# A change to a kernel

A Trainium2 kernel in raw Bass for eight cores. Each change is traced through the code before it is run; then its result is given, and at the end why.

## The inputs

From the reference program:

~~~python
D_MODEL = 1024
BATCH = 8
SEQ = 4096
DEPTH = 2
DEC_BATCH = 2
DEC_SEQ = 16384
MIX_WIDTH = D_MODEL
ATT_WIDTH = MIX_WIDTH // 2
MLSTM_WIDTH = MIX_WIDTH - ATT_WIDTH
ATT_HEADS = 4
ATT_VDIM = ATT_WIDTH // ATT_HEADS
ATT_QKDIM = ATT_VDIM // 2
MLSTM_HEADS = 4
MLSTM_DH = MLSTM_WIDTH // MLSTM_HEADS
N_GATES = 4 * MLSTM_HEADS
CONV_W = 5
FFN_HIDDEN = ((8 * D_MODEL + 3 * 256 - 1) // (3 * 256)) * 256
Q_BLOCK = 128
CHUNK = 128
EPS = 1e-6
ATT_QK_COLS = ATT_HEADS * 2 * ATT_QKDIM
IN_COLS = 2 * ATT_QK_COLS + ATT_WIDTH + 4 * MLSTM_WIDTH + N_GATES
SPLIT_POINTS = (
    ATT_QK_COLS,
    2 * ATT_QK_COLS,
    2 * ATT_QK_COLS + ATT_WIDTH,
    2 * ATT_QK_COLS + ATT_WIDTH + 2 * MLSTM_WIDTH,
    2 * ATT_QK_COLS + ATT_WIDTH + 3 * MLSTM_WIDTH,
    2 * ATT_QK_COLS + ATT_WIDTH + 4 * MLSTM_WIDTH,
)
def setup_inputs(seed: int = 0) -> dict:
    key = jax.random.key(seed)
    ks = jax.random.split(key, 16)
    f32 = jnp.float32
    def nrm(k, shape, s):
        return s * jax.random.normal(k, shape, f32)
    x_prompt = jax.random.normal(ks[0], (BATCH, SEQ, D_MODEL), f32)
    x_sample = jax.random.normal(ks[1], (DEC_BATCH, DEC_SEQ, D_MODEL), f32)
    norm1_w = 1.0 + nrm(ks[2], (DEPTH, D_MODEL), 0.01)
    w_in = nrm(ks[3], (DEPTH, D_MODEL, IN_COLS), D_MODEL ** -0.5)
    f_base = jnp.linspace(3.0, 6.0, MLSTM_HEADS, dtype=f32)
    b_gate = jnp.concatenate(
        [nrm(ks[4], (DEPTH, 2 * MLSTM_HEADS), 0.1),
         jnp.concatenate([f_base, f_base])[None, :] + nrm(ks[5], (DEPTH, 2 * MLSTM_HEADS), 0.1)],
        axis=-1)
    conv_w = nrm(ks[6], (DEPTH, CONV_W, 2 * MLSTM_WIDTH), CONV_W ** -0.5)
    conv_b = nrm(ks[7], (DEPTH, 2 * MLSTM_WIDTH), 0.01)
    lam = nrm(ks[8], (DEPTH, 4, ATT_QKDIM), 0.1)
    att_norm_w = 1.0 + nrm(ks[9], (DEPTH, ATT_VDIM), 0.01)
    mlstm_norm_w = 1.0 + nrm(ks[10], (DEPTH, MLSTM_HEADS, MLSTM_DH), 0.01)
    w_out = nrm(ks[11], (DEPTH, MIX_WIDTH, D_MODEL), MIX_WIDTH ** -0.5)
    norm2_w = 1.0 + nrm(ks[12], (DEPTH, D_MODEL), 0.01)
    w_ffn_in = nrm(ks[13], (DEPTH, D_MODEL, 2 * FFN_HIDDEN), D_MODEL ** -0.5)
    w_ffn_out = nrm(ks[14], (DEPTH, FFN_HIDDEN, D_MODEL), FFN_HIDDEN ** -0.5)
    final_norm_w = 1.0 + nrm(ks[15], (D_MODEL,), 0.01)
    return {"x_prompt": x_prompt, "x_sample": x_sample, "norm1_w": norm1_w, "w_in": w_in,
            "b_gate": b_gate, "conv_w": conv_w, "conv_b": conv_b, "lam": lam,
            "att_norm_w": att_norm_w, "mlstm_norm_w": mlstm_norm_w, "w_out": w_out,
            "norm2_w": norm2_w, "w_ffn_in": w_ffn_in, "w_ffn_out": w_ffn_out,
            "final_norm_w": final_norm_w}
~~~

## The kernel

This version passes the check below. Parts that the changes do not touch are left out, as marked.

~~~python
import math
from contextlib import ExitStack
import numpy as np
import ml_dtypes
import concourse.bass as bass
import concourse.mybir as mybir
from concourse.bass_utils import run_bass_kernel_spmd
F32 = mybir.dt.float32
BF16 = mybir.dt.bfloat16
AF = mybir.ActivationFunctionType
ALU = mybir.AluOpType
AX = mybir.AxisListType
D = 1024
FF = 2816
EPS = 1e-6
# ... lines 16 to 21 left out
class Prog:
# ... lines 23 to 34 left out
    def add(self, eng, fn, r=(), w=(), dma=False):
        deps = set(self.pending[eng])
        self.pending[eng] = set()
        for b in r:
            t = self.lastw.get(b)
            if t is not None:
                deps.add(t)
        for b in w:
            t = self.lastw.get(b)
            if t is not None:
                deps.add(t)
            for e2, i2 in self.rd_e.get(b, {}).items():
                deps.add(('e', e2, i2))
            for t2 in self.rd_d.get(b, ()):
                deps.add(t2)
        idx = len(self.ops[eng])
        if dma:
            n = self.ndma[eng]
            self.ndma[eng] += 1
            tok = ('d', eng, n)
            if n >= NSLOT:
                deps.add(('d', eng, n - NSLOT))
        else:
            tok = ('e', eng, idx)
        deps = {t for t in deps
                if not (t[0] == 'e' and t[1] == eng and not dma and (eng == 'pe' or not SAME_SYNC))}
        for b in r:
            if dma:
                self.rd_d.setdefault(b, []).append(tok)
            else:
                self.rd_e.setdefault(b, {})[eng] = idx
        for b in w:
            self.lastw[b] = tok
            self.rd_e[b] = {}
            self.rd_d[b] = []
        self.ops[eng].append([fn, deps, tok, False])
        return tok
# ... lines 72 to 86 left out
    def emit(self, block):
# ... lines 88 to 93 left out
        last = {e: 0 for e in self.engs}
# ... lines 95 to 106 left out
        def run(e, eo):
# ... lines 108 to 122 left out
            if e == 'sp':
                for q in ('sp', 'pool'):
                    n = self.ndma[q]
                    for k in range(max(0, n - NSLOT), n):
                        kk, s, v = semval(('d', q, k))
                        if waited.get(kk, 0) < v:
                            eo.wait_ge(s, v)
                            waited[kk] = v
                for q in self.engs:
                    if q != 'sp' and last[q] > 0:
                        eo.wait_ge(self.esem[q], last[q])
        @block.tensor
        def _(eo):
            run('pe', eo)
        @block.scalar
        def _(eo):
            run('act', eo)
        @block.vector
        def _(eo):
            run('dve', eo)
        @block.gpsimd
        def _(eo):
            run('pool', eo)
        @block.sync
        def _(eo):
            run('sp', eo)
def build(seq_lens, dbg=False, att_full=False, nlayers=2):
# ... lines 150 to 184 left out
    for si_, S_ in enumerate(seq_lens):
        o_ = _Scr()
        sfx = "_%d" % si_
        o_.qT = dscr("s_qT" + sfx, [4, 128, S_], BF16)
        o_.kT = dscr("s_kT" + sfx, [4, 128, S_], BF16)
        o_.Vx = dscr("s_Vx" + sfx, [S_, 4, 129], BF16)
        o_.MVx = dscr("s_MVx" + sfx, [S_, 4, 129], BF16)
        o_.MO = dscr("s_MO" + sfx, [S_, 512], F32)
        o_.CB = dscr("s_CB" + sfx, [S_ // 128, 128, 516], BF16)
        o_.mqT = dscr("s_mqT" + sfx, [512, S_], BF16)
        o_.mkT = dscr("s_mkT" + sfx, [512, S_], BF16)
        o_.mixT = dscr("s_mixT" + sfx, [1024, S_], BF16)
        o_.X1 = dscr("s_X1" + sfx, [S_, D], F32)
        SCS.append(o_)
    cur = [SCS[0]]
    with ExitStack() as st:
        P = Prog(nc, st)
        arena = st.enter_context(nc.sbuf_tensor("arena", [128, ACOLS], F32))
        psq = st.enter_context(nc.psum_tensor("psq", [128, 4, 512], F32))
        ps = [psq[:, i, :] for i in range(4)] + \
             [st.enter_context(nc.psum_tensor("ps%d" % i, [128, 512], F32))[:, :] for i in range(4, 8)]
        block = st.enter_context(nc.Block())
        def V(off, n, dt=F32, pat=None, **kw):
            ap = arena[:, off:off + n]
            if dt is BF16:
                ap = ap.bitcast(BF16)
            if pat:
                ap = ap.rearrange(pat, **kw)
            return ap
        def psb(i):
# ... lines 215 to 220 stand in the diff
            P.add('pe', lambda e: e.transpose(out, in_, ident), r, w)
        def act(out, in_, func, r=(), w=(), **kw):
            P.add('act', lambda e: e.activation(out=out, in_=in_, func=func, **kw), r, w)
        def cp(eng, out, in_, r=(), w=()):
            if eng == 'act':
                P.add('act', lambda e: e.copy(out=out, in_=in_), r, w)
            else:
                P.add(eng, lambda e: e.tensor_copy(out=out, in_=in_), r, w)
        def ts(eng, out, in0, s1, s2, op0, op1=None, r=(), w=()):
            if op1 is None:
                P.add(eng, lambda e: e.tensor_scalar(out=out, in0=in0, scalar1=s1, scalar2=None, op0=op0), r, w)
            else:
                P.add(eng, lambda e: e.tensor_scalar(out=out, in0=in0, scalar1=s1, scalar2=s2, op0=op0, op1=op1), r, w)
        def tt(eng, out, in0, in1, op, r=(), w=()):
            P.add(eng, lambda e: e.tensor_tensor(out=out, in0=in0, in1=in1, op=op), r, w)
        def stt(eng, out, in0, scalar, in1, op0, op1, r=(), w=()):
            P.add(eng, lambda e: e.scalar_tensor_tensor(out=out, in0=in0, scalar=scalar, in1=in1, op0=op0, op1=op1), r, w)
        def gather(out, src, i, w):
# ... lines 239 to 247 stand in the diff
        nw2 = V(o, 16); o += 16
        cwt = V(o, 80); o += 80
        cbt = V(o, 16); o += 16
        fnwb = V(o, 1024); o += 1024
        bgb = V(o, 32); o += 32
        nlam = V(o, 8); o += 8
        zer = V(o, 8, BF16); o += 8
        gidx = V(o, seq_lens[1] // 128).bitcast(mybir.dt.int32); o += seq_lens[1] // 128
        qmk = V(o, 4); o += 4
        PH3 = o
        cf = V(o, 1536); o += 1536
        lamb = V(o, 512); o += 512
        anwb = V(o, 256); o += 256
        mnwb = V(o, 1024); o += 1024
        assert o <= PH
# ... lines 263 to 271 left out
        ident_b = cbf[:, 0:128]
# ... lines 273 to 294 left out
        P.barrier()
# ... lines 296 to 304 left out
        P.barrier()
        def phase1(l, jobs):
# ... lines 307 to 311 left out
            xt = [V(b + i * 4096, 4096, F32, "p (s d) -> p s d", s=4) for i in range(2)]; b += 8192
            xn = [V(b + i * 512, 512, BF16) for i in range(2)]; b += 1024
            hT = [V(b + i * 2048, 2048, BF16, "p (c t) -> p c t", c=8) for i in range(2)]; b += 4096
            junk = V(b, 512, BF16); b += 512
            smv = V(b, 16); b += 16
# ... lines 317 to 329 left out
            for S, xin, scr, rot in jobs:
                for s_ in range(S // 512):
                    work.append((S, xin, scr, rot, s_))
# ... lines 333 to 339 stand in the diff
                cnt['ev'] += 1
                return 'dve' if cnt['ev'] % 3 == 0 else 'act'
            def loadx(w):
                S, xin, scr, rot, s_ = work[w]
                xb = w % 2
                if rot:
                    for sub in range(4):
                        gather(xt[xb][:, sub, :], xin, s_ * 4 + sub, ['xt%d' % xb])
                else:
                    dma('sp', xt[xb], xin[s_ * 512:(s_ + 1) * 512, :].rearrange("(s p) d -> p s d", p=128), w=['xt%d' % xb])
            def normA(w, nsub=4):
                xb = w % 2
                xk = 'xt%d' % xb
# ... lines 353 to 376 stand in the diff
                S, xin, scr, rot, s_ = work[w]
                n = S // 512
                nown = QS // 512 if rot else n
                p, q = w % 3, (w - 1) % 3
                lo = 0 if s_ <= nown else 4
                keys = [('pb', p, k) for k in range(lo, 8)]
                seam = rot and s_ * 512 % QS == 0
                mk = qmk[:, s_ * 512 // QS:s_ * 512 // QS + 1] if seam else 1.0
                if s_ > 0:
                    pk_ = [('pb', q, k) for k in range(lo, 8)]
                    ts('dve', PB[q][:, lo:8, 514:516], PB[p][:, lo:8, 2:4], mk, None, ALU.mult, r=keys, w=[('hr', q)])
# ... lines 388 to 400 left out
            def conv(w, blk):
                a = cnt['acc'] % 3
                cnt['acc'] += 1
                c0 = (l * 8 + blk) * 5
                p = w % 3
                rk = [('pb', p, blk), ('hl', p), ('hr', p)]
                ts('dve', acc[a], PB[p][:, blk, 0:512], cwt[:, c0:c0 + 1], None, ALU.mult, r=rk, w=[('acc', a)])
                for k in range(1, 5):
                    stt('dve', acc[a], PB[p][:, blk, k:k + 512], cwt[:, c0 + k:c0 + k + 1], acc[a], ALU.mult, ALU.add,
                        r=rk + [('acc', a)], w=[('acc', a)])
                silus.append((w, blk, a))
                if len(silus) > 1:
                    silu(*silus.pop(0))
            def silu(w, blk, a):
                S, xin, scr, rot, s_ = work[w]
                t0 = s_ * 512
                oi = cnt['ob'] % 3
# ... lines 418 to 437 left out
            def mains(w, cv):
                S, xin, scr, rot, s_ = work[w]
                xb = w % 2
                t0 = s_ * 512
                own = s_ < (QS // 512 if rot else S // 512)
                edge = rot and s_ == QS // 512
                hk = [('hT', xb, sub) for sub in range(4)]
                p = w % 3
                sq_ = 'pool' if w == 0 else 'sp'
                def wk(c0, n):
                    if w > 0:
# ... lines 449 to 458 stand in the diff
                    cp(evac_eng(), PB[p][:, blk, 2:2 + nt], ps[bk][:, 0:nt], r=[('ps', bk)], w=[('pb', p, blk)])
                halo(w)
                if w + 1 < NW:
                    normA(w + 1)
                for cb_ in range(0 if own else 4, 8):
                    bk = group(w, cb_ * 128, 128, wk, True, hk=hk)
                    fi = cnt['fo'] % 4
                    cnt['fo'] += 1
                    eng = evac_eng()
                    if cb_ < 4:
                        cp(eng, fo[fi], ps[bk][:, :], r=[('ps', bk)], w=[('fo', fi)])
                        dma(sq_, scr.qT[cb_, :, t0:t0 + 512], fo[fi], r=[('fo', fi)])
                    else:
                        if eng == 'act':
                            act(fo[fi], ps[bk][:, :], AF.Copy, r=[('ps', bk)], w=[('fo', fi)], scale=0.125)
                        else:
                            ts('dve', fo[fi], ps[bk][:, :], 0.125, None, ALU.mult, r=[('ps', bk)], w=[('fo', fi)])
# ... lines 476 to 486 stand in the diff
                        bk = group(w, col0, 512, wk, False, sub=sub, hk=hk)
                        src = ps[bk][:, :]
                        if which == 'av':
                            cp(evac_eng(), vt[i2][:, :, 0:128], src.rearrange("p (h e) -> p h e", h=4),
                               r=[('ps', bk), ('vt1', i2)], w=[('vt', i2)])
                            dma(sq_, scr.Vx[tk:tk + 128, :, :], vt[i2], r=[('vt', i2)])
                        elif which == 'mv':
                            cp(evac_eng(), mvt[i2][:, :, 0:128], src.rearrange("p (h e) -> p h e", h=4),
                               r=[('ps', bk), ('mvt1', i2)], w=[('mvt', i2)])
                            dma(sq_, scr.MVx[tk:tk + 128, :, :], mvt[i2], r=[('mvt', i2)])
                            conv_some(1)
                        else:
                            act(og[i2], src, AF.Tanh, r=[('ps', bk)], w=[('og', i2)], scale=0.5)
                            stt('dve', mot, og[i2], 1.0, mnwb[:, l * 512:(l + 1) * 512], ALU.add, ALU.mult,
                                r=[('og', i2)], w=['mot'])
                            dma(sq_, scr.MO[tk:tk + 128, :], mot, r=['mot'])
# ... lines 503 to 510 stand in the diff
                own = s_ < (QS // 512 if rot else S // 512)
                return [(w, blk) for blk in (range(8) if own else range(4, 8))]
            def prehalo(w):
                normA(w, 1)
                normX(w, 0)
                normT(w, 0, hTm, 'hTm')
# ... lines 517 to 525 left out
            def weights(c0, n):
                last_ = max(([6, 7, 8, 9, 10, 11, 0, 1, 2, 3, 4, 5, 12, 13, 14, 15].index(sl)
                             for sl in range(c0 // 225, (c0 + n - 1) // 225 + 1)))
                while wtodo and len(wdone) < last_ + 2:
# ... lines 530 to 532 left out
                    sk = 'stg%d' % i
                    dma('sp', stg[i], wv[:, :, sl * 225:(sl + 1) * 225], w=[sk])
                    for ch in range(8):
                        o_, i_ = Wb[:, ch, sl * 225:(sl + 1) * 225], stg[i][:, ch, :]
# ... lines 537 to 552 left out
            for i in range(2):
                P.add('dve', lambda e, a=vt[i][:, :, 128:129]: e.memset(a, 1.0), [], [('vt1', i)])
                P.add('dve', lambda e, a=mvt[i][:, :, 128:129]: e.memset(a, 1.0), [], [('mvt1', i)])
            for sub in range(4):
                normX(0, sub)
                normT(0, sub, *hdst(0, sub))
# ... lines 559 to 570 stand in the diff
        def key_tiles(h, qt, NKT, rot):
            if att_full:
                return list(range(NKT))
            dmin = 40.0 / SLOPES[h]
            if rot:
                lo = int(math.floor((qt * 512 - dmin) / 128.0))
                hi = int(math.floor((qt * 512 + 511 + dmin) / 128.0))
                return sorted({k % NKT for k in range(lo, hi + 1)})
            lo = max(0, int(math.floor((qt * 512 - dmin) / 128.0)))
            hi = min(NKT - 1, int(math.floor((qt * 512 + 511 + dmin) / 128.0)))
            return list(range(lo, hi + 1))
        def phase_att(l, jobs):
            SM = max(S for S, _, _ in jobs)
            b = PH
            NKM = SM // 128
            kTs = V(b, SM, BF16, "p (m t) -> p m t", m=2); b += SM
            Vs = V(b, (NKM * 129 + 1) // 2, BF16)[:, 0:NKM * 129].rearrange("p (k e) -> p k e", k=NKM); b += (NKM * 129 + 1) // 2
# ... lines 588 to 594 stand in the diff
            ot = [V(b + i * 256, 256, BF16) for i in range(2)]; b += 512
            sm = V(b, 32); b += 32
            gen = mlstm_gen(l, b, jobs)
            accreg = [(4 + (a // 3), (a % 3) * 129) for a in range(8)]
            KCH = min([2048] + [S for S, _, _ in jobs])
            tiles = [(j, h, qt) for j, (S, rot, _) in enumerate(jobs) for h in range(4)
                     for qt in range((QS if rot else S) // 512)]
            kt_of = [key_tiles(h, qt, jobs[j][0] // 128, jobs[j][1]) for j, h, qt in tiles]
            first_use, last_use = {}, {}
            for n, (j, h, qt) in enumerate(tiles):
# ... lines 605 to 608 left out
            def load_k(j, h, ch):
                c0 = ch * KCH
                S, rot, scr = jobs[j]
# ... lines 612 to 615 left out
            def load_v(j, h, ch):
                c0 = ch * KCH
                S, rot, scr = jobs[j]
# ... lines 619 to 625 left out
            def load_q(n):
                j, h, qt = tiles[n]
                S, rot, scr = jobs[j]
                t0 = qt * 512
# ... lines 630 to 641 left out
            def stageA(g):
                n, i, kt, _ = steps[g]
                j, h, qt = tiles[n]
# ... lines 645 to 670 left out
            def stageB(g):
                b0 = (g % 2) * 2
                act(pT2[g % 3], psq[:, b0:b0 + 2, :], AF.Exp, r=[('ps', b0), ('ps', b0 + 1)],
                    w=[('pT', g % 3, 0), ('pT', g % 3, 1)])
            def stageC(g):
                n, i, kt, cnt = steps[g]
                for m in range(2):
                    for sub in range(4):
                        bk, c0 = accreg[m * 4 + sub]
                        a_ = m * 4 + sub
# ... lines 681 to 720 stand in the diff
            load_q(0)
            for hc in loads_at.get(-1, []):
# ... lines 723 to 726 left out
            for g in range(NS):
                n, i, kt, cnt = steps[g]
                stageB(g)
                if g + 2 < NS:
                    stageA(g + 2)
                stageC(g)
# ... lines 733 to 749 stand in the diff
        def mlstm_gen(l, b, jobs, dry=False):
            if dry:
                for S, rot, scr in jobs:
                    NC = S // 128
                    NCO = QS // 128 if rot else NC
                    for _ in range(7 + 3 * (NC - 1) + 8 * NCO + 3 * (NC - NCO) + 2):
                        yield
                return
            NCM = max(S for S, _, _ in jobs) // 128
            def A(n, dt=F32, pat=None, **kw):
                nonlocal b
                v = V(b, n, dt, pat, **kw)
                b += n
                return v
            def A2(n, dt=F32, pat=None, **kw):
                return [A(n, dt, pat, **kw) for _ in range(2)]
            EXM = [[A(NCM * 4) for _ in range(4)] for _ in range(2)]
            qc = A2(256, BF16, "p (h t) -> p h t", h=4)
            kc = A2(256, BF16, "p (h t) -> p h t", h=4)
            vx = A2(258, BF16, "p (h e) -> p h e", h=4)
            mo = A2(512, F32, "p (h e) -> p h e", h=4)
            cbl = A2(258, BF16, "p (h e) -> p h e", h=4)
            vs1 = A2(258, BF16, "p (h e) -> p h e", h=4)
            smk = A2(256, BF16, "p (h j) -> p h j", h=4)
# ... lines 774 to 780 stand in the diff
            memb = A(256, BF16, "p (h e) -> p h e", h=4)
            mstf = A(1024)
            mst = mstf.bitcast(BF16).rearrange("p (h t) -> p h t", h=4)
# ... lines 784 to 790 stand in the diff
            for S, rot, scr in jobs:
                NC = S // 128
                NCO = QS // 128 if rot else NC
                G = scr.Gs
                EX = [[EXM[d][k][:, 0:NC * 4].rearrange("p (c h) -> p c h", h=4) for k in range(4)] for d in range(2)]
                lf = [lfm[d][:, 0:NC * 4].rearrange("p (c h) -> p c h", h=4) for d in range(2)]
                for d in range(2):
                    fg = G[:, :, 8 + 4 * d:12 + 4 * d]
                    lk = 'm_mst'
                    stt('dve', lf[d], fg, -1.0, fg, ALU.mult, ALU.max, r=[], w=[lk])
                    act(lf[d], lf[d], AF.Exp, r=[lk], w=[lk], scale=-1.0)
# ... lines 802 to 804 left out
                for d in range(2):
                    ig = G[:, :, 4 * d:4 * d + 4]
                    lk = 'm_mst'
                    xk = [('m_ex', d, k) for k in range(4)]
# ... lines 809 to 818 left out
                    for k in range(4):
                        act(EX[d][k], EX[d][k], AF.Exp, r=[xk[k]], w=[xk[k]])
                for d in (1, 0):
# ... lines 822 to 825 left out
                    P.add('pool', lambda e, d=d: e.memset(Cst[d], 0.0), [], ck)
                    if d == 0 and not rot:
                        P.add('pool', lambda e: e.memset(Cb[0], 0.0), [], [('m_Cb', 0)])
                    x = [('m_ex', d, k) for k in range(4)]
# ... lines 830 to 846 stand in the diff
                            mm(pk[:, i * 129:(i + 1) * 129], kk[:, h, :], vx[bi][:, h, :], True, True,
                               r=['m_kk', ('m_vx', bi)], w=[B7])
                        for i in range(2):
                            h = half * 2 + i
# ... lines 851 to 865 stand in the diff
                    load(0)
                    for ii, c in enumerate(order):
                        bi = ii % 2
# ... lines 869 to 871 left out
                        if rot and c % NCO == (0 if d == 0 else NCO - 1):
                            k_ = (c // NCO + d) % 4
                            ts('dve', Cst[d], Cst[d], qmk[:, k_:k_ + 1], None, ALU.mult, r=ck, w=ck)
                            if own and d == 0:
                                cp('pool', Cb[0], Cst[0], r=ck, w=[('m_Cb', 0)])
# ... lines 877 to 908 left out
                        for e_ in range(2):
                            cs, csk = (Cb[0], ('m_Cb', 0)) if e_ == 0 else (cbl[bi], ('m_cbl', bi))
                            for half in range(2):
# ... lines 912 to 925 left out
                                if e_ == 1 and half == 1:
                                    for f_ in range(2):
                                        stt('dve', dd[:, 4 * f_:4 * f_ + 4].unsqueeze(2), nd[f_][:, :, 128:129], -1.0,
                                            nd[f_][:, :, 128:129], ALU.mult, ALU.max,
                                            r=[('m_nd', f_, 0), ('m_nd', f_, 1)], w=[('m_dd', f_)])
                                    ts('dve', dd[:, 0:8], dd[:, 0:8], 1.0, None, ALU.max,
                                       r=[('m_dd', 0), ('m_dd', 1)], w=[('m_dd', 0), ('m_dd', 1)])
                                    P.add('dve', lambda e: e.reciprocal(out=dd[:, 8:16], in_=dd[:, 0:8]),
                                          [('m_dd', 0), ('m_dd', 1)], ['m_rd'])
                                    for f_ in range(2):
                                        tt('pool', hh[f_], nd[f_][:, :, 0:128], bc(dd[:, 8 + 4 * f_:12 + 4 * f_], 128), ALU.mult,
                                           r=[('m_nd', f_, 0), ('m_nd', f_, 1), 'm_rd'], w=[('m_hh', f_)])
                                yield
                        kstage(bi, c)
# ... lines 940 to 958 stand in the diff
            Wo = V(b, 4096, BF16, "p (c n) -> p c n", c=8); b += 4096
            W1 = V(b, 22528, BF16, "p (c n) -> p c n", c=8); b += 22528
            W2 = V(b, 11264, BF16, "p (c n) -> p c n", c=22); b += 11264
            sb0 = b
            xt, mx, hT = [], [], []
            for i in range(2):
                xt.append(V(b, 2048, F32, "p (s d) -> p s d", s=2)); b += 2048
                mx.append(V(b, 1024, BF16, "p (c t) -> p c t", c=8)); b += 1024
                hT.append(V(b, 1024, BF16, "p (c t) -> p c t", c=8)); b += 1024
            aT = V(b, 2816, BF16, "p (c t) -> p c t", c=22); b += 2816
            xn = [V(b + i * 512, 512, BF16) for i in range(2)]; b += 1024
            sg = [V(b + i * 256, 256) for i in range(3)]; b += 768
            smv = V(b, 16); b += 16
# ... lines 972 to 991 left out
            def weights(upto):
                while nit[0] < min(upto, len(items)):
                    src, dst, c0, n0, nch, wd, sc, key, sl = items[nit[0]]
                    i = nit[0] % 4
                    nit[0] += 1
                    sk = stgk[i]
                    st_ = stgv[i].rearrange("p (c n) -> p c n", c=nch)
                    dma('sp', st_, src, w=sk)
                    for q in range(1024 // 256):
                        ch, hf = q * 256 // wd, q * 256 % wd
                        o_ = dst[:, c0 + ch, n0 + hf:n0 + hf + 256]
                        i_ = st_[:, ch, hf:hf + 256]
                        eng = 'pool' if (nit[0] * 4 + q) % 3 == 0 else 'dve'
                        kk_ = (key, c0 + ch, (n0 + hf) // 256)
                        if sc is None:
                            cp(eng, o_, i_, r=sk, w=[kk_])
                        else:
                            ts(eng, o_, i_, sc[:, l * 8 + c0 + ch:l * 8 + c0 + ch + 1], None, ALU.mult, r=sk, w=[kk_])
            def wkey(key, ch, col0, n):
# ... lines 1011 to 1017 stand in the diff
            for S, xin, xout, final, scr_, rot in jobs:
                for it in range((QS if rot else S) // 256):
                    work.append((it, xin, xout, final, scr_, rot))
            def load(w):
                it, xin, xout, final, scr_, rot = work[w]
                p, t0 = w % 2, it * 256
                if rot:
                    for sub in range(2):
                        gather(xt[p][:, sub, :], xin, it * 2 + sub, [('xt', p, sub, 0), ('xt', p, sub, 1)])
# ... lines 1027 to 1030 left out
            def outproj(w):
                p = w % 2
                for sub in range(2):
                    for n in range(2):
# ... lines 1035 to 1037 left out
                               ch == 0, ch == 7, r=[('mx', p)] + (
                                   wkey('Wo', ch, n * 512, 512) if w == 0 else []), w=[('ps', bk)])
                        tt('dve', xt[p][:, sub, n * 512:(n + 1) * 512], xt[p][:, sub, n * 512:(n + 1) * 512], ps[bk][:, :],
# ... lines 1041 to 1052 stand in the diff
                    sumsq(p, sub, 4 * p + sub)
                rstd(4 * p, ('rs', p))
                for sub in range(2):
                    ts('dve', xn[sub], xt[p][:, sub, :], smv[:, 4 * p + sub:4 * p + sub + 1], None, ALU.mult,
# ... lines 1057 to 1069 stand in the diff
                bk = nbank()
                for half in range(2):
                    for ch in range(8):
                        mm(ps[bk][:, half * 256:half * 256 + 256], W1[:, ch, half * FF + j * 128:half * FF + (j + 1) * 128],
                           hT[p][:, ch, :], ch == 0, ch == 7, r=hk + (wkey(('W1', half * FF), ch, half * FF + j * 128, 128) if w == 0 else []),
                           w=[('ps', bk)])
                act(sg[j % 3], ps[bk][:, 0:256], AF.Silu, r=[('ps', bk)], w=[('sg', j % 3)])
                tt('dve', aT[:, j, :], sg[j % 3], ps[bk][:, 256:512], ALU.mult, r=[('sg', j % 3), ('ps', bk)],
                   w=[('aT', j)])
            def down(w, sub, n):
# ... lines 1080 to 1085 left out
                tt('dve', xt[p][:, sub, n * 512:(n + 1) * 512], xt[p][:, sub, n * 512:(n + 1) * 512], ps[bk][:, :],
                   ALU.add, r=[('ps', bk), ('xt', p, sub, n)], w=[('xt', p, sub, n)])
            def finish(w):
                it, xin, xout, final, scr_, rot = work[w]
                p, t0 = w % 2, it * 256
# ... lines 1091 to 1099 stand in the diff
                    for sub in range(2):
                        stt('dve', xt[p][:, sub, :], xt[p][:, sub, :], smv[:, 8 + sub:9 + sub], fnwb, ALU.mult, ALU.mult,
                            r=[('xt', p, sub, 0), ('xt', p, sub, 1), ('rsf', 0), ('ss', 8), ('ss', 9)],
                            w=[('xt', p, sub, 0), ('xt', p, sub, 1)])
                dma('pool', xout[t0:t0 + 256, :].rearrange("(s p) d -> p s d", p=128), xt[p],
                    r=[('xt', p, sub, n) for sub in range(2) for n in range(2)])
            NW = len(work)
# ... lines 1107 to 1110 left out
            trans(0)
            for w in range(NW):
                if 0 < w < NW - 1:
                    load(w + 1)
                for j in range(10):
                    if w == 0:
                        weights(8 + (j // 4 + 1) * 8 + 3)
                    up(w, j)
# ... lines 1119 to 1124 stand in the diff
                    up(w, j)
                if w == 0 and NW > 1:
                    load(1)
# ... lines 1128 to 1135 stand in the diff
                    trans(1)
                finish(w)
            P.barrier()
        for l in range(nlayers):
# ... lines 1140 to 1142 left out
            if l > 0:
                load_aux()
                P.barrier()
# ... lines 1146 to 1168 left out
    for s, sg in enumerate((1.0, -1.0)):
# ... lines 1170 to 1188 left out
    for s, sg in enumerate((1.0, -1.0)):
# ... lines 1190 to 1224 left out
def kernel(x_prompt, x_sample, norm1_w, w_in, b_gate, conv_w, conv_b, lam, att_norm_w, mlstm_norm_w,
# ... lines 1226 to 1228 left out
    B, S, _ = x_prompt.shape
    DB, DS, _ = x_sample.shape
    n = 8
    key = (S, DS)
    if key not in _CACHE:
# ... lines 1234 to 1252 left out
~~~

## The check

Each version is built for the chip and then run in the instruction-level simulator with its race detector on. The run must end, and the outputs must be finite and agree with the reference within bounds. A version can fail by a data race, a semaphore race, a deadlock, NaN or inf, wrong values, a read of memory that it has not written, or a refusal by the build. The simulator fills memory that was never written with NaN and refuses most reads of bytes that still belong to an earlier tile.

## Change 1, to the kernel above

~~~diff
--- before.py
+++ after.py
@@ -215,6 +215,8 @@
             return ps[i][:, :].bitcast(BF16)
         def dma(q, out, in_, r=(), w=()):
             P.add(q, lambda e: e.dma_start(out=out, in_=in_), r, w, dma=True)
+        def dmaT(out, in_, r=(), w=()):
+            P.add('sp', lambda e: e.dma_start_transpose(out=out, in_=in_), r, w, dma=True)
         def mm(out, lhsT, rhs, start, stop, r=(), w=()):
             P.add('pe', lambda e: e.matmul(out, lhsT=lhsT, rhs=rhs, start=start, stop=stop), r, w)
         def tr(out, in_, ident, r=(), w=()):
@@ -239,9 +241,8 @@
             P.add('pool', lambda e: e.indirect_dma_start(
                 out=out, out_offset=None, in_=src,
                 in_offset=bass.IndirectOffsetOnAxis(ap=gidx[:, i:i + 1], axis=0)), [], w, dma=True)
-        def rsqrt_chain(v, n, key):
-            act(v, v, AF.Sqrt, r=[key], w=[key])
-            P.add('dve', lambda e: e.reciprocal(out=v, in_=v), [key], [key])
+        def rsqrt(v, keys):
+            ts('dve', v, v, EPS, -0.5, ALU.add, ALU.pow, r=keys, w=keys)
         o = 0
         cbf = V(o, 320, BF16); o += 320
         nw1 = V(o, 16); o += 16
@@ -333,7 +334,7 @@
             NW = len(work)
             cnt = {'bank': 0, 'ev': 0, 'fo': 0, 'ob': 0, 'acc': 0}
             def nbank():
-                k = 2 + cnt['bank'] % 6
+                k = cnt['bank'] % 8
                 cnt['bank'] += 1
                 return k
             def evac_eng():
@@ -353,24 +354,16 @@
                 c0 = xb * 4
                 for sub in range(nsub):
                     c = c0 + sub
-                    act(junk, xt[xb][:, sub, :], AF.Square, r=[xk], w=['junk', ('ss', c)], accum_out=smv[:, c:c + 1])
-                sk = [('ss', c0 + i) for i in range(nsub)]
-                v = smv[:, c0:c0 + nsub]
-                ts('dve', v, v, 1.0 / D, EPS, ALU.mult, ALU.add, r=sk, w=sk)
-                act(v, v, AF.Sqrt, r=sk, w=sk)
-                P.add('dve', lambda e: e.reciprocal(out=v, in_=v), sk, sk)
+                    act(junk, xt[xb][:, sub, :], AF.Square, r=[xk], w=['junk', ('ss', c)], scale=1.0 / 32,
+                        accum_out=smv[:, c:c + 1])
+                rsqrt(smv[:, c0:c0 + nsub], [('ss', c0 + i) for i in range(nsub)])
             def normX(w, sub):
                 c = w % 2 * 4 + sub
                 nb = sub % 2
                 act(xn[nb], xt[w % 2][:, sub, :], AF.Copy, r=['xt%d' % (w % 2), ('ss', c)], w=[('xn', nb)],
                     scale=smv[:, c:c + 1])
             def normT(w, sub, dst, dk):
-                nb = sub % 2
-                pb = psb(nb)
-                for ch in range(8):
-                    tr(pb[:, ch * 128:(ch + 1) * 128], xn[nb][:, ch * 128:(ch + 1) * 128], ident_b,
-                       r=[('xn', nb)], w=[('ps', nb)])
-                cp('dve', dst, pb.rearrange("p (c t) -> p c t", c=8), r=[('ps', nb)], w=[dk])
+                dmaT(dst, xn[sub % 2], r=[('xn', sub % 2)], w=[dk])
             def hdst(w, sub):
                 return hT[w % 2][:, :, sub * 128:(sub + 1) * 128], ('hT', w % 2, sub)
             def halo(w):
@@ -449,10 +442,15 @@
                         return []
                     weights(c0, n)
                     return [('Wb', sl, ch) for sl in range(c0 // 225, (c0 + n - 1) // 225 + 1) for ch in range(8)]
+                last = w + 1 == NW
                 def conv_some(n):
-                    for _ in range(n):
+                    for _ in range(2 * n if last else n):
                         if cv:
                             conv(*cv.pop(0))
+                def ahead(sub):
+                    if not last:
+                        normX(w + 1, sub)
+                        normT(w + 1, sub, *hdst(w + 1, sub))
                 for blk in (range(8) if own or edge else range(4, 8)):
                     nt = 2 if blk < 4 and not own else 512
                     bk = group(w, 1536 + blk * 128, 128, wk, True, nt=nt, hk=hk)
@@ -476,11 +474,13 @@
                         dma(sq_, scr.kT[cb_ - 4, :, t0:t0 + 512], fo[fi], r=[('fo', fi)])
                     if cb_ % 2 == 1:
                         conv_some(1)
+                    if cb_ in (5, 7):
+                        ahead(cb_ // 2 - 2)
                 for sub in range(4):
                     tk = t0 + sub * 128
                     i2 = sub % 2
-                    if w + 1 < NW:
-                        normX(w + 1, sub)
+                    if sub < 2:
+                        ahead(sub + 2)
                     for which, col0 in (('av', 1024), ('mv', 2560), ('mo', 3072)):
                         if which == 'mo' and not own:
                             continue
@@ -503,8 +503,8 @@
                     bk = group(w, 3584, 16, wk, False, sub=sub, hk=hk)
                     tt('dve', scr.Gs[:, s_ * 4 + sub, :], ps[bk][:, 0:16], bgb[:, l * 16:(l + 1) * 16], ALU.add,
                        r=[('ps', bk)], w=[('Gs', w, sub)])
-                    if w + 1 < NW:
-                        normT(w + 1, sub, *hdst(w + 1, sub))
+                    if last:
+                        conv_some(1)
                 conv_some(len(cv))
             def convs(w):
                 S, xin, scr, rot, s_ = work[w]
@@ -559,12 +559,10 @@
             fetch(1)
             for w in range(NW):
                 fetch(w + 2)
-                mains(w, convs(w - 1) if w > 0 else [])
+                mains(w, (convs(w - 1) if w > 0 else []) + (convs(w) if w + 1 == NW else []))
                 if w + 2 < NW and work[w + 2][3] and work[w + 2][4] == 0:
                     prehalo(w + 2)
                     loadx(w + 2)
-            for c_ in convs(NW - 1):
-                conv(*c_)
             while silus:
                 silu(*silus.pop(0))
             P.barrier()
@@ -588,7 +586,7 @@
             qx = [V(b + i * 1024, 1024, BF16, "p (s m t) -> p s m t", s=2, m=2) for i in range(2)]; b += 2048
             pT2 = [V(b + i * 512, 512, BF16, "p (m t) -> p m t", m=2) for i in range(3)]
             pT = [[pT2[i][:, m, :] for m in range(2)] for i in range(3)]; b += 1536
-            ov = [V(b, 1032, F32, "p (a e) -> p a e", a=8)] * 2; b += 1032
+            ov = V(b, 1032, F32, "p (a e) -> p a e", a=8); b += 1032
             av = V(b, 512, F32, "p (a e) -> p a e", a=4); b += 512
             av2 = V(b, 512, F32, "p (a e) -> p a e", a=4); b += 512
             obf = [V(b + i * 256, 256, BF16, "p (a e) -> p a e", a=4) for i in range(2)]; b += 512
@@ -681,40 +679,36 @@
                         mm(ps[bk][:, c0:c0 + 129], pT[g % 3][m][:, sub * 128:(sub + 1) * 128], Vs[:, kt, :],
                            i == 0 and a_ % 3 == 0, i == cnt - 1 and (a_ % 3 == 2 or a_ == 7),
                            r=[('pT', g % 3, m), ('Vs', kt * 128 // KCH)], w=[('acc', bk)])
-            def epi1(n):
-                o_ = ov[n % 2]
+            ovk = [('ov', 0, 4), ('ov', 0, 5), ('ov', 0, 6)]
+            def epiA(n):
                 for bk in range(4, 7):
                     na = 3 if bk < 6 else 2
-                    cp('dve', o_[:, (bk - 4) * 3:(bk - 4) * 3 + na, :],
+                    cp('dve', ov[:, (bk - 4) * 3:(bk - 4) * 3 + na, :],
                        ps[bk][:, 0:na * 129].rearrange("p (a e) -> p a e", a=na),
                        r=[('acc', bk)], w=[('ov', 0, bk)])
-                ovk = [('ov', 0, 4), ('ov', 0, 5), ('ov', 0, 6)]
-                P.add('dve', lambda e: e.reciprocal(out=sm[:, 0:8].unsqueeze(2), in_=o_[:, :, 128:129]), ovk, ['rinv'])
+            def epiB(n):
+                P.add('dve', lambda e: e.reciprocal(out=sm[:, 0:8].unsqueeze(2), in_=ov[:, :, 128:129]), ovk, ['rinv'])
                 ts('dve', sm[:, 8:12], sm[:, 4:8], nlam[:, l:l + 1], None, ALU.mult, r=['rinv'], w=['rl'])
-                tt('dve', av, o_[:, 0:4, 0:128], sm[:, 0:4].unsqueeze(2).to_broadcast([128, 4, 128]), ALU.mult,
+                tt('dve', av, ov[:, 0:4, 0:128], sm[:, 0:4].unsqueeze(2).to_broadcast([128, 4, 128]), ALU.mult,
                    r=ovk + ['rinv'], w=['av'])
-                tt('dve', av2, o_[:, 4:8, 0:128], sm[:, 8:12].unsqueeze(2).to_broadcast([128, 4, 128]), ALU.mult,
+            def epiC(n):
+                tt('dve', av2, ov[:, 4:8, 0:128], sm[:, 8:12].unsqueeze(2).to_broadcast([128, 4, 128]), ALU.mult,
                    r=ovk + ['rl'], w=['av2'])
                 tt('dve', av, av, av2, ALU.add, r=['av', 'av2'], w=['av'])
                 tt('pool', av2, av, av, ALU.mult, r=['av'], w=['av2'])
+            def epiD(n):
                 P.add('dve', lambda e: e.tensor_reduce(out=sm[:, 16:20], in_=av2, axis=AX.X, op=ALU.add), ['av2'], ['ssq'])
-                ts('dve', sm[:, 16:20], sm[:, 16:20], 1.0 / 128, EPS, ALU.mult, ALU.add, r=['ssq'], w=['ssq'])
-            def epi2(n):
-                act(sm[:, 20:24], sm[:, 16:20], AF.Ln, r=['ssq'], w=['lnq'])
-                act(sm[:, 24:28], sm[:, 20:24], AF.Exp, r=['lnq'], w=['rsq'], scale=-0.5)
-                for sub in range(4):
-                    stt('dve', obf[n % 2][:, sub, :], av[:, sub, :], sm[:, 24 + sub:25 + sub],
-                        anwb[:, l * 128:(l + 1) * 128], ALU.mult, ALU.mult, r=['av', 'rsq'], w=[('obf', n % 2)])
-            def epi3(n):
+                ts('dve', sm[:, 16:20], sm[:, 16:20], 1.0 / 128, None, ALU.mult, r=['ssq'], w=['ssq'])
+                rsqrt(sm[:, 16:20], ['ssq'])
+            def epiE(n, sub):
+                stt('dve', obf[n % 2][:, sub, :], av[:, sub, :], sm[:, 16 + sub:17 + sub],
+                    anwb[:, l * 128:(l + 1) * 128], ALU.mult, ALU.mult, r=['av', 'ssq'], w=[('obf', n % 2)])
+            def epiF(n):
+                dmaT(ot[n % 2].rearrange("p (a q) -> p a q", a=4), obf[n % 2].rearrange("p a e -> p (a e)"),
+                     r=[('obf', n % 2)], w=[('ot', n % 2)])
+            def epiG(n):
                 j, h, qt = tiles[n]
-                t0 = qt * 512
-                oi = n % 2
-                pb = psb(7)
-                for sub in range(4):
-                    tr(pb[:, sub * 128:(sub + 1) * 128], obf[oi][:, sub, :], ident_b,
-                       r=[('obf', oi)], w=[('ps', 7)])
-                cp('dve', ot[oi], pb[:, 0:512], r=[('ps', 7)], w=[('ot', oi)])
-                dma('pool', jobs[j][2].mixT[h * 128:(h + 1) * 128, t0:t0 + 512], ot[oi], r=[('ot', oi)])
+                dma('pool', jobs[j][2].mixT[h * 128:(h + 1) * 128, qt * 512:(qt + 1) * 512], ot[n % 2], r=[('ot', n % 2)])
             pend = []
             todo = sum(1 for _ in mlstm_gen(l, b, jobs, True))
             done = 0
@@ -733,17 +727,19 @@
                 while done < todo * (g + 1) // NS:
                     next(gen)
                     done += 1
-                pend = [(t - 1, f, a) for t, f, a in pend]
-                while pend and pend[0][0] <= 0:
-                    _, f, a = pend.pop(0)
-                    f(a)
+                for t, f, a in pend:
+                    if t == g:
+                        f(*a)
+                pend = [x for x in pend if x[0] > g]
                 if i == cnt - 1:
                     for hc in loads_at.get(n, []):
                         load_v(*hc)
-                    epi1(n)
-                    pend += [(6, epi2, n), (8, epi3, n)]
-            for _, f, a in pend:
-                f(a)
+                    epiA(n)
+                    pend += [(g + 1, epiB, (n,)), (g + 2, epiC, (n,)), (g + 4, epiD, (n,)), (g + 5, epiE, (n, 0)),
+                             (g + 5, epiE, (n, 1)), (g + 6, epiE, (n, 2)), (g + 6, epiE, (n, 3)), (g + 8, epiF, (n,)),
+                             (g + 11, epiG, (n,))]
+            for t, f, a in pend:
+                f(*a)
             for _ in gen:
                 pass
             P.barrier()
@@ -774,7 +770,7 @@
             kk = A(256, BF16, "p (h d) -> p h d", h=4)
             nd = [A(516, F32, "p (h e) -> p h e", h=4) for _ in range(2)]
             hh = [A(512, F32, "p (h e) -> p h e", h=4) for _ in range(2)]
-            sq = A(512, F32, "p (h e) -> p h e", h=4)
+            kn = A2(256, BF16, "p (h d) -> p h d", h=4)
             dd = A(32)
             Cst = [A(516, F32, "p (h e) -> p h e", h=4) for _ in range(2)]
             Cb = A2(258, BF16, "p (h e) -> p h e", h=4)
@@ -784,7 +780,6 @@
             lfm = [mstf[:, d * 512:d * 512 + NCM * 4] for d in range(2)]
             assert b <= GTOP, (b, GTOP)
             pk = ps[7]
-            pkb = psb(7)
             B7 = ('ps', 7)
             def bc(ap, n):
                 return ap.unsqueeze(2).to_broadcast([128, ap.shape[1], n])
@@ -830,17 +825,15 @@
                     def load(ii, d=d, order=order):
                         c = order[ii]
                         t0, bi, own = c * 128, ii % 2, order[ii] < NCO
-                        dma('sp', kc[bi], scr.mkT[:, t0:t0 + 128].rearrange("(h d) t -> d h t", h=4), w=[('m_kc', bi)])
+                        dmaT(kn[bi].rearrange("p (o h) d -> p o (h d)", o=1), scr.mkT[:, t0:t0 + 128], w=[('m_kn', bi)])
                         dma('sp', vx[bi], scr.MVx[t0:t0 + 128, :, :], w=[('m_vx', bi)])
                         if d == 0 and own:
+                            dma('sp', kc[bi], scr.mkT[:, t0:t0 + 128].rearrange("(h d) t -> d h t", h=4), w=[('m_kc', bi)])
                             dma('sp', qc[bi], scr.mqT[:, t0:t0 + 128].rearrange("(h d) t -> d h t", h=4), w=[('m_qc', bi)])
                             dma('sp', cbl[bi], scr.CB[c].rearrange("p (h e) -> p h e", h=4),
                                 r=[('m_CBd', c)], w=[('m_cbl', bi)])
                     def kstage(bi, c, d=d, x=x):
-                        for h in range(4):
-                            tr(pkb[:, h * 128:(h + 1) * 128], kc[bi][:, h, :], ident_b, r=[('m_kc', bi)], w=[B7])
-                        tt('dve', kk, pkb[:, 0:512].rearrange("p (h d) -> p h d", h=4), bc(EX[d][2][:, c, :], 128), ALU.mult,
-                           r=[B7, x[2]], w=['m_kk'])
+                        tt('dve', kk, kn[bi], bc(EX[d][2][:, c, :], 128), ALU.mult, r=[('m_kn', bi), x[2]], w=['m_kk'])
                     def cstage(bi, c, half, d=d, x=x):
                         for i in range(2):
                             h = half * 2 + i
@@ -851,15 +844,12 @@
                             stt('dve', Cst[d][:, h, :], Cst[d][:, h, :], EX[d][3][:, c, h:h + 1], pk[:, i * 129:(i + 1) * 129],
                                 ALU.mult, ALU.add, r=[('m_C', d, h), x[3], B7], w=[('m_C', d, h)])
                     def tail1(c):
-                        act(dd[:, 20:24], dd[:, 16:20], AF.Ln, r=['m_ss'], w=['m_ln'])
-                        act(dd[:, 24:28], dd[:, 20:24], AF.Exp, r=['m_ln'], w=['m_rs'], scale=-0.5)
-                        tt('dve', hh[0], hh[0], bc(dd[:, 24:28], 128), ALU.mult, r=[('m_hh', 0), 'm_rs'], w=[('m_hh', 0)])
+                        tt('dve', hh[0], hh[0], bc(dd[:, 16:20], 128), ALU.mult, r=[('m_hh', 0), 'm_ss'], w=[('m_hh', 0)])
                         tt('dve', memb, hh[0], mo[c % 2], ALU.mult, r=[('m_hh', 0), ('m_mo', c % 2)], w=['m_memb'])
                     def tail2(c):
-                        for h in range(4):
-                            tr(pkb[:, h * 128:(h + 1) * 128], memb[:, h, :], ident_b, r=['m_memb'], w=[B7])
-                        cp('dve', mst[:, :, (c % 4) * 128:(c % 4 + 1) * 128],
-                           pkb[:, 0:512].rearrange("p (h t) -> p h t", h=4), r=[B7], w=['m_mst'])
+                        dmaT(mst[:, :, (c % 4) * 128:(c % 4 + 1) * 128], memb.rearrange("p h e -> p (h e)"),
+                             r=['m_memb'], w=['m_mst'])
+                    def tail3(c):
                         if c % 4 == 3:
                             dma('pool', scr.mixT[512:1024, (c // 4) * 512:(c // 4 + 1) * 512].rearrange("(h e) t -> e h t", h=4),
                                 mst, r=['m_mst'])
@@ -940,19 +930,23 @@
                         yield
                         cstage(bi, c, 0)
                         tt('dve', hh[0], hh[0], hh[1], ALU.add, r=[('m_hh', 0), ('m_hh', 1)], w=[('m_hh', 0)])
-                        tt('pool', sq, hh[0], hh[0], ALU.mult, r=[('m_hh', 0)], w=['m_sq'])
+                        tt('pool', hh[1], hh[0], hh[0], ALU.mult, r=[('m_hh', 0)], w=[('m_hh', 1)])
+                        if c > 0:
+                            tail3(c - 1)
                         yield
                         cstage(bi, c, 1)
                         cp('pool', Cb[0], Cst[0], r=ck, w=[('m_Cb', 0)])
-                        P.add('dve', lambda e: e.tensor_reduce(out=dd[:, 16:20], in_=sq, axis=AX.X, op=ALU.add),
-                              ['m_sq'], ['m_ss'])
-                        ts('dve', dd[:, 16:20], dd[:, 16:20], 1.0 / 128, EPS, ALU.mult, ALU.add, r=['m_ss'], w=['m_ss'])
+                        P.add('dve', lambda e: e.tensor_reduce(out=dd[:, 16:20], in_=hh[1], axis=AX.X, op=ALU.add),
+                              [('m_hh', 1)], ['m_ss'])
+                        ts('dve', dd[:, 16:20], dd[:, 16:20], 1.0 / 128, None, ALU.mult, r=['m_ss'], w=['m_ss'])
+                        rsqrt(dd[:, 16:20], ['m_ss'])
                         dma('sp', mo[bi], scr.MO[c * 128:(c + 1) * 128, :].rearrange("p (h e) -> p h e", h=4), w=[('m_mo', bi)])
                         yield
                         if c == NCO - 1:
                             tail1(c)
                             yield
                             tail2(c)
+                            tail3(c)
                             yield
         def phase3(l, jobs):
             b = PH3
@@ -1011,7 +1005,7 @@
                 return [(key, ch, c) for c in range(col0 // 256, (col0 + n - 1) // 256 + 1)]
             bank = [0]
             def nbank():
-                k = 1 + bank[0] % 7
+                k = bank[0] % 8
                 bank[0] += 1
                 return k
             work = []
@@ -1041,12 +1035,10 @@
                            ALU.add, r=[('ps', bk), ('xt', p, sub, n)], w=[('xt', p, sub, n)])
             def sumsq(p, sub, c):
                 act(xn[sub], xt[p][:, sub, :], AF.Square, r=[('xt', p, sub, 0), ('xt', p, sub, 1)],
-                    w=[('xn', sub), ('ss', c)], accum_out=smv[:, c:c + 1])
+                    w=[('xn', sub), ('ss', c)], scale=1.0 / 32, accum_out=smv[:, c:c + 1])
             def rstd(c, key):
-                ts('dve', smv[:, c:c + 2], smv[:, c:c + 2], 1.0 / D, EPS, ALU.mult, ALU.add,
+                ts('dve', smv[:, c:c + 2], smv[:, c:c + 2], EPS, -0.5, ALU.add, ALU.pow,
                    r=[('ss', c), ('ss', c + 1)], w=[key])
-                act(smv[:, c:c + 2], smv[:, c:c + 2], AF.Sqrt, r=[key], w=[key])
-                P.add('dve', lambda e: e.reciprocal(out=smv[:, c:c + 2], in_=smv[:, c:c + 2]), [key], [key])
             def norm(w):
                 p = w % 2
                 for sub in range(2):
@@ -1057,13 +1049,8 @@
                        r=[('xt', p, sub, 0), ('xt', p, sub, 1), ('rs', p), ('ss', 4 * p + sub)], w=[('xn', sub)])
             def trans(w):
                 p = w % 2
-                pb = psb(0)
                 for sub in range(2):
-                    for ch in range(8):
-                        tr(pb[:, ch * 128:(ch + 1) * 128], xn[sub][:, ch * 128:(ch + 1) * 128], ident_b,
-                           r=[('xn', sub)], w=[('ps', 0)])
-                    cp('dve', hT[p][:, :, sub * 128:(sub + 1) * 128], pb.rearrange("p (c t) -> p c t", c=8),
-                       r=[('ps', 0)], w=[('hT', p, sub)])
+                    dmaT(hT[p][:, :, sub * 128:(sub + 1) * 128], xn[sub], r=[('xn', sub)], w=[('hT', p, sub)])
             def up(w, j):
                 p = w % 2
                 hk = [('hT', p, 0), ('hT', p, 1)]
@@ -1091,9 +1078,9 @@
                 if final:
                     for sub in range(2):
                         act(sg[sub].bitcast(BF16), xt[p][:, sub, 0:512], AF.Square, r=[('xt', p, sub, 0)],
-                            w=[('sg', sub), ('ss', 8 + sub)], accum_out=smv[:, 8 + sub:9 + sub])
+                            w=[('sg', sub), ('ss', 8 + sub)], scale=1.0 / 32, accum_out=smv[:, 8 + sub:9 + sub])
                         act(sg[sub].bitcast(BF16), xt[p][:, sub, 512:1024], AF.Square, r=[('xt', p, sub, 1)],
-                            w=[('sg', sub), ('ss', 10 + sub)], accum_out=smv[:, 10 + sub:11 + sub])
+                            w=[('sg', sub), ('ss', 10 + sub)], scale=1.0 / 32, accum_out=smv[:, 10 + sub:11 + sub])
                     tt('dve', smv[:, 8:10], smv[:, 8:10], smv[:, 10:12], ALU.add,
                        r=[('ss', 8), ('ss', 9), ('ss', 10), ('ss', 11)], w=[('ss', 8), ('ss', 9)])
                     rstd(8, ('rsf', 0))
@@ -1119,6 +1106,7 @@
                 if 0 < w < NW - 1:
                     outproj(w + 1)
                     norm(w + 1)
+                    trans(w + 1)
                 for j in range(10, 22):
                     if w == 0:
                         weights(8 + (j // 4 + 1) * 8 + 3 if j < 20 else len(items))
@@ -1128,8 +1116,6 @@
                 for sub in range(2):
                     for n in range(2):
                         down(w, sub, n)
-                        if sub == 0 and n == 1 and 0 < w < NW - 1:
-                            trans(w + 1)
                 if w == 0 and NW > 1:
                     outproj(1)
                     norm(1)
~~~

### Trace

1. Hunks in order.
- Helpers: `dmaT` is added (a transposing DMA on `sp`), and `rsqrt_chain` becomes `rsqrt`, one `tensor_scalar` with add then pow.
- phase1: `nbank` covers banks 0 to 7, `normA` folds 1/D into `scale=1.0 / 32`, and `normT` becomes `dmaT`.
- `mains`: `ahead` runs the next tile's normX/normT earlier. The last tile drains its own convolutions inside `mains`.
- Attention: `ov` becomes a single tile, and the epilogue splits into epiA to epiG with absolute step numbers. Bank 7 transposes become `dmaT`.
- mLSTM: `sq` becomes `kn` and `pkb` goes. K is transposed from DRAM, the squares go to `hh[1]`, and `tail3` is split off.
- phase3: `nbank` covers 0 to 7, `rstd` uses pow, `trans` uses `dmaT` and is called earlier.

2. Is each transpose shaped right? In `normT`, `xn` is [128, 1024] bf16 and `dst` is [128, 8, 128]. The removed copy gave dst[p, c, t] = xn[t, c*128+p], so the form is in [T, C*128] to out [128, C, T].
- `ot` viewed as (4, 128) from `obf` [128, 512] is C=4, T=128, which gives ot[e, a, q]. This matches the four removed transposes.
- `mst[:, :, (c % 4) * 128:...]` from `memb` is the same form.
- `kn` viewed as [128, 1, 512] from `mkT[:, t0:t0+128]`, which is [512, 128], is C=1, T=512. Then kn[t, h, d] = mkT[h*128+d, t0+t], the value the removed `tr` of `kc` produced.
All are 2-byte with row counts that are multiples of 16, and all write SBUF.

3. Could two transposing streams overlap? The Trainium skill's DMA page says transposes in flight from different streams corrupt each other. `dmaT` always names `'sp'`. The pool DMAs shown are plain writes or the row `gather`, which has no transpose. There is one stream only, and no remote write appears in the printed lines.

4. Alignment. The DMA page lists 32-byte SBUF alignment for the transpose. PH3 in columns is 320+16+16+80+16+1024+32+8+8+gidx+4, with gidx 128 for 16384 rows, giving 1652. That is 6608 bytes, 16 modulo 32. In phase3, Wo, W1, W2, xt and mx add multiples of 8 columns, so `hT` starts 16 bytes past a 32-byte line, relative to the arena.

For `kn`, the widths before it that are not multiples of 8 are vx 516, cbl 516 and vs1 516, plus nd 1032, which is a multiple of 8. So `kn` sits 4 columns (16 bytes) off the mLSTM base. The value of PH and the arena's own base are not printed. The page states the requirement without saying whether the build or the simulator tests it at a 16-byte offset. This stays open as the main risk.

5. Order behind the transposes. `dmaT` goes through `P.add(..., dma=True)`, so its token is ('d','sp',n) and a slot is reused only after n - NSLOT has finished. The PE reader of hT holds key ('hT', xb, sub), whose `lastw` is that token. `xn` is protected in reverse: normX for sub 2 writes ('xn', 0) and collects `rd_d` from the sub 0 transpose. For `mst`, four transposes share key `m_mst`, each depending on the one before. The pool store therefore waits on the last and, by the chain, on all four. No reliance on queue order is found.

6. Deadlock through the now busier sp queue? Every dependency in `add` points at an operation already added, and each engine runs in that same order, so no cycle can form.

7. `ahead` at the first trip. With w=0, `normA(1)` follows `halo(0)`; cb_=5 gives 5//2-2=0 and cb_=7 gives 1. The sub loop then calls ahead(2) and ahead(3). Every sub is covered once. When not own, range(4,8) still contains 5 and 7. The target hT[1] is not what tile 0 reads. A middle tile w=5 writes hT[0], last read by w=4, under the same keys. The last tile does nothing in `ahead`.

8. Last tile's convolutions: do they read PB before it is filled? cv is convs(w-1) then convs(w). Every `conv_some` call in the printed lines follows the blk evacuation loop and `halo(w)`. No later halo preceded these convolutions in the old order either, since they ran straight after `mains(NW-1)`. The final `conv_some(len(cv))` drains the rest.

9. Attention epilogue overlap. SLOPES is unprinted. If dmin were as low as 40, an edge tile would have 5 steps. Then epiA(n+1) comes at the end of g+5 and epiB(n+1) at g+6. epiE(n, 2) and (n, 3) are also due at g+6 but stand earlier in `pend`, so `av` and `sm[:, 16:20]` are read before being overwritten. epiC(n) at g+2 is past `ov` before epiA(n+1). epiF(n+2) comes at g+18 or later, after epiG(n) at g+11. The leftover list runs tile by tile in order. Single buffers suffice.

10. Arithmetic. Summing (x/32)^2 gives sum/1024, and D is 1024. The final norm scales both halves alike and adds them. Attention and mLSTM multiply by 1/128 first, then add EPS and take the power -0.5. Readers take `sm[:, 16+sub]` and `dd[:, 16:20]`, where the results now live. No printed skill line forbids pow on VectorE; the Trainium skill does not list it.

11. mLSTM. `kc` is loaded only when d == 0 and own, while kstage now reads `kn`, loaded on every trip. Any other reader of `kc` is in left-out lines. The keys of `hh[1]`: dve reads it in the add, pool overwrites it, dve reduces it, and the next pool write waits on that read through ('m_hh', 1). At c=4, tail3(3) stores after tail2(3), whose call is left out, and before tail2(4); the end case calls tail2 then tail3. The dry yield count is unaffected, since no yield is added. Sizes match: sq 512 against kn 2 x 256, and ov stays 1032.

12. PSUM and phase3. Banks 0 and 1 in phase1 and 0 in phase3 carried only the removed transposes in printed lines, and now join under the same ('ps', k) keys. `trans(w+1)` follows norm(w+1) for 0 < w < NW-1, and trans(1) remains for w=0. `rstd` writes key ('rs', p) while reading the ss keys, and the next Square on ('ss', c) waits for the norm's read of that key.

13. Weighing. No ordering, index or arithmetic fault is found. The riskiest new access is the transpose into `hT` in phase3, 16 bytes off a 32-byte line; its order is closed by `w=[('hT', p, sub)]`, its alignment is not closed by any printed line. If it fails, a build refusal is the likeliest form. The forecast is a pass with that reservation.

Verdict before the run: it passes the check (chance of passing: 66 in 100).

### Result

The version was refused by the build.

~~~text
AssertionError: DMA transpose output arena starts 16 bytes past a 32-byte boundary of its SBUF partition; it must start on one, or hardware writes part of the output 32 bytes too far, past its end.
  line 146, in emit: @block.sync
  line 148, in _: run('sp', eo)
  line 118, in run: ins = fn(eo)
  line 219, in <lambda>: P.add('sp', lambda e: e.dma_start_transpose(out=out, in_=in_), r, w, dma=True)
~~~

## Trying a fix

Step 4 found this fault: `hT` in phase3 and, if `PH` is aligned, `kn` start 4 columns, the message's 16 bytes, past a 32-byte boundary. The message names only `arena`, not which output. Multiples of 8 columns are needed under every `dmaT` destination, from `PH` too.

~~~diff
--- before.py
+++ after.py
@@ -311,4 +311,5 @@
             hTm = V(GTOP - 512, 512, BF16, "p (c t) -> p c t", c=8)
             b += 3600
+            b = (b + 7) // 8 * 8
             xt = [V(b + i * 4096, 4096, F32, "p (s d) -> p s d", s=4) for i in range(2)]; b += 8192
             xn = [V(b + i * 512, 512, BF16) for i in range(2)]; b += 1024
@@ -580,5 +581,5 @@
         def phase_att(l, jobs):
             SM = max(S for S, _, _ in jobs)
-            b = PH
+            b = (PH + 7) // 8 * 8
             NKM = SM // 128
             kTs = V(b, SM, BF16, "p (m t) -> p m t", m=2); b += SM
@@ -763,4 +764,5 @@
             qc = A2(256, BF16, "p (h t) -> p h t", h=4)
             kc = A2(256, BF16, "p (h t) -> p h t", h=4)
+            kn = A2(256, BF16, "p (h d) -> p h d", h=4)
             vx = A2(258, BF16, "p (h e) -> p h e", h=4)
             mo = A2(512, F32, "p (h e) -> p h e", h=4)
@@ -771,5 +773,4 @@
             nd = [A(516, F32, "p (h e) -> p h e", h=4) for _ in range(2)]
             hh = [A(512, F32, "p (h e) -> p h e", h=4) for _ in range(2)]
-            kn = A2(256, BF16, "p (h d) -> p h d", h=4)
             dd = A(32)
             Cst = [A(516, F32, "p (h e) -> p h e", h=4) for _ in range(2)]
@@ -950,5 +951,5 @@
                             yield
         def phase3(l, jobs):
-            b = PH3
+            b = (PH3 + 7) // 8 * 8
             Wo = V(b, 4096, BF16, "p (c n) -> p c n", c=8); b += 4096
             W1 = V(b, 22528, BF16, "p (c n) -> p c n", c=8); b += 22528
@@ -963,5 +964,5 @@
             xn = [V(b + i * 512, 512, BF16) for i in range(2)]; b += 1024
             sg = [V(b + i * 256, 256) for i in range(3)]; b += 768
-            smv = V(b, 16); b += 16
+            smv = V(b, 12); b += 12
             assert b <= ACOLS, b
             stgk = [[('xt', 1, 0, 0), ('xt', 1, 0, 1)], [('xt', 1, 1, 0), ('xt', 1, 1, 1)],
~~~

Phase3 starts at column 1656 and keeps its end, since `smv` uses columns 0 to 11 only. `kn` moves ahead of the 258-wide tiles at no cost, and `mst` stays on a multiple of 8. Rounding costs at most 4 columns elsewhere if `PH` is 4 modulo 8, against unprinted limits. Left open are the placement of `hTm`, allocated in left-out lines, and faults that the refusal hid. A pass is more likely than not. Chance of passing: 73 in 100.

The patched version was refused by the build.

~~~text
DOES NOT COMPILE: (TensorScalarPtr: I-231896)Source Kernel "build:"File "kernel.py",line 235 [INTERNAL_ERROR] [NCC_IXCG864] ISA check failed
 6# 0x00005591BC3C459B in bin/walrus_driver
[cut]
~~~

### A second try, on top of the first

The alignment fault is gone: the build now passes every `dma_start_transpose` and reaches the code generator, which shows a second fault that the assertion hid. The ISA check refuses a `TensorScalarPtr` made at line 235. Counted on from line 219 of the first message, that is the two-operation `tensor_scalar` inside `ts`. The printed two-operation calls that the change added are those in `rsqrt` and `rstd`, both `ALU.add` then `ALU.pow`; pairs such as `ALU.mult`, `ALU.add` compiled before. The backtrace is cut and names no operand, so `pow` is the likely cause by elimination. A repair has to supply the power -0.5 without `pow` at both places: a single `ALU.add` of `EPS`, then `Ln` and `Exp` with scale -0.5 in `rsqrt`, and `Sqrt` with `reciprocal` in `rstd`, all used by the passing kernel.

~~~diff
--- before.py
+++ after.py
@@ -243,5 +243,7 @@
                 in_offset=bass.IndirectOffsetOnAxis(ap=gidx[:, i:i + 1], axis=0)), [], w, dma=True)
         def rsqrt(v, keys):
-            ts('dve', v, v, EPS, -0.5, ALU.add, ALU.pow, r=keys, w=keys)
+            ts('dve', v, v, EPS, None, ALU.add, r=keys, w=keys)
+            act(v, v, AF.Ln, r=keys, w=keys)
+            act(v, v, AF.Exp, r=keys, w=keys, scale=-0.5)
         o = 0
         cbf = V(o, 320, BF16); o += 320
@@ -1039,6 +1041,8 @@
                     w=[('xn', sub), ('ss', c)], scale=1.0 / 32, accum_out=smv[:, c:c + 1])
             def rstd(c, key):
-                ts('dve', smv[:, c:c + 2], smv[:, c:c + 2], EPS, -0.5, ALU.add, ALU.pow,
+                ts('dve', smv[:, c:c + 2], smv[:, c:c + 2], EPS, None, ALU.add,
                    r=[('ss', c), ('ss', c + 1)], w=[key])
+                act(smv[:, c:c + 2], smv[:, c:c + 2], AF.Sqrt, r=[key], w=[key])
+                P.add('dve', lambda e: e.reciprocal(out=smv[:, c:c + 2], in_=smv[:, c:c + 2]), [key], [key])
             def norm(w):
                 p = w % 2
~~~

No `pow` remains in the printed lines, and each replacement is an operation the passing kernel already compiled. The results stay in the same columns under the same keys, so every reader waits for the last step. `Ln` and `Exp` are new in phase1, where the mean square is near 1 and the rounding is small against bf16. The open risk is a further refusal or a race among the transposes, which the simulator has not yet run. Chance of passing: 77 in 100.

The patched version passed the check.

The pass confirms both cures together: aligned transpose outputs, and `Ln`/`Exp` or `Sqrt`/`reciprocal` in place of `pow`; the patched version was not run on a chip. It gives up the rsqrt in one VectorE instruction. No run tested the roundings of `b` one by one; that `smv` needs no more than 12 columns rests on printed lines. That `pow` was the refused operation is still reached by elimination. The second try called every replacement one that the passing kernel had compiled; its printed lines show `Ln`, `Exp`, `Sqrt` and `reciprocal`, but no `tensor_scalar` with `ALU.add` alone, and it is this pass that shows the build accepts that form. The first diff does print the line of `hTm`, at `GTOP - 512`; only `GTOP` is unprinted, and the build raised no objection to that place.

## Why change 1 failed

Two rules decide the case. The output of a DMA transpose in SBUF must start on a 32-byte boundary, as the Trainium skill's page on DMA lists. `V` cuts tiles from the F32 `arena`, so such a tile must start on a multiple of 8 columns.

Before the change the same data came through `tr` into PSUM and a `cp` or `tt`. An engine operand in SBUF needs only a start at a multiple of its element size, so tiles of 258 columns and a 4-column `qmk` did no harm. The change turned tiles laid out for that rule into transpose outputs.

The second rule is that an operation that can be written in `tensor_scalar` must also pass the code generator's ISA check, which came after the alignment assertion and was hidden by it. The add-then-`pow` pair is the likely offender: with it replaced at both printed places the version compiles and passes. The earlier chains used operations that the build accepts.

On a chip. The build refuses this version, so no program exists and nothing reaches a chip.

The trace in hindsight. Step 4 reached the fault and then let it go. It computed the offset of phase3's `hT` and of `kn`, then left the matter open over whether the build or the simulator tests the rule. A listed hardware requirement that printed sums break should have decided the forecast.

The unprinted PH was no way out: PH3 is a sum of printed widths. Step 13 kept the fault as a reservation and named phase3's `hT` alone, although mLSTM's loads of `kn` are added to `sp` earlier. Step 4 also did not place `mst`, whose start is sound only because the 516 columns of `Cb` cancel the offset left by `vx`, `cbl` and `vs1`.

Step 10 let `ALU.pow` stand although no printed line of the passing kernel uses it. The first try kept it as well, and the build then refused a two-operation `tensor_scalar`. The patched version, without `pow`, passed, so the orders and indices that the other steps found sound met no objection in the simulator.

To carry over. When a change turns an SBUF tile into the output of a DMA transpose, add up the tile's start in bytes and require a multiple of 32, as the page on DMA lists. A sum that breaks a listed requirement decides the forecast. An operation that the passing kernel does not use in its printed lines is a risk of its own, since one refusal can hide the next.
